# A change to a kernel

A Trainium2 kernel in Tile for eight cores. Each change is traced through the code before it is run; then its result is given, and at the end why.

## The inputs

From the reference program:

~~~python
D_MODEL = 1024
BATCH = 1
SEQ = 1024
DEPTH = 1
DEC_BATCH = 1
DEC_SEQ = 512
PAST_LEN = 128
M_HEADS = 4
M_HEAD_DIM = 256
M_WIDTH = M_HEADS * M_HEAD_DIM
M_CHUNK = 128
M_CONV = 3
A_PATTERNS = ((128, 1), (512, 4), (2048, 16))
N_GROUPS = 3
A_HEADS = 8
A_HEAD_DIM = 64
A_WIDTH = A_HEADS * A_HEAD_DIM
A_QBLOCK = 64
N_BUCKETS = 32
MAX_DISTANCE = 1024
EPS = 1e-6
N_BRANCHES = 2
IN_SPLITS = (2 * M_WIDTH, M_WIDTH, M_WIDTH, M_WIDTH, 2 * M_HEADS, 2 * M_HEADS,
             3 * N_GROUPS * A_WIDTH, A_WIDTH, N_BRANCHES * D_MODEL)
IN_COLS = sum(IN_SPLITS)
kernel_name = "hybrid_mlstm_dilated_attn_encoder"
_drawn_inputs = setup_float32
def setup_float32(seed: int = 0) -> dict:
    key = jax.random.key(0)
    ks = jax.random.split(key, 14)
    f32 = jnp.float32
    nrm = lambda k_, shape: jax.random.normal(k_, shape, f32)
    return {
        "x_prompt": nrm(ks[0], (BATCH, SEQ, D_MODEL)),
        "x_sample": nrm(ks[1], (DEC_BATCH, DEC_SEQ, D_MODEL)),
        "pre_norm_w": 1.0 + 0.1 * nrm(ks[2], (DEPTH, D_MODEL)),
        "w_in": nrm(ks[3], (DEPTH, D_MODEL, IN_COLS)) * D_MODEL ** -0.5,
        "m_conv_w": nrm(ks[4], (DEPTH, M_CONV, 2 * M_WIDTH)) * M_CONV ** -0.5,
        "m_conv_b": 0.01 * nrm(ks[5], (DEPTH, 2 * M_WIDTH)),
        "m_igate_b": 0.1 * nrm(ks[6], (DEPTH, 2, M_HEADS)),
        "m_fgate_b": jnp.linspace(3.0, 6.0, M_HEADS, dtype=f32)[None, None, :] + 0.1 * nrm(ks[7], (DEPTH, 2, M_HEADS)),
        "m_head_norm_w": 1.0 + 0.1 * nrm(ks[8], (DEPTH, M_HEADS, M_HEAD_DIM)),
        "w_proj_m": nrm(ks[9], (DEPTH, M_WIDTH, D_MODEL)) * M_WIDTH ** -0.5,
        "w_proj_a": nrm(ks[10], (DEPTH, A_WIDTH, D_MODEL)) * A_WIDTH ** -0.5,
        "w_out": nrm(ks[11], (DEPTH, D_MODEL, D_MODEL)) * D_MODEL ** -0.5,
        "post_norm_w": 1.0 + 0.1 * nrm(ks[12], (DEPTH, D_MODEL)),
        "rel_bias_table": 0.5 * nrm(ks[13], (N_BUCKETS, N_GROUPS, A_HEADS)),
    }
def setup_float32(seed=0):
    import zlib
    import numpy as np
    out = dict(_drawn_inputs(seed))
    spreads = {}
    factors = {'m_conv_b': 8.0, 'm_igate_b': 42.989}
    for name, (base, spread) in spreads.items():
        noise = np.random.default_rng([zlib.crc32(name.encode()), seed]).standard_normal(out[name].shape)
        drawn = base * np.exp(spread * noise) if base else spread * noise
        out[name] = __import__('jax').numpy.asarray(drawn.astype(out[name].dtype))
    for name, factor in factors.items():
        out[name] = (out[name] * factor).astype(out[name].dtype)
    return out
def setup_inputs():
    return {k: jnp.asarray(v).astype(jnp.bfloat16) for k, v in setup_float32(0).items()}
~~~

## The kernel

This version passes the check below. Parts that the changes do not touch are left out, as marked.

~~~python
import functools
import math
import ml_dtypes
import numpy as np
import concourse.bass as bass
from concourse import mybir
from concourse.kernels.custom_comms.operand import DstId, remote_transfer
from concourse.libnrt import PhysicalAddress, get_dma_mask_from_physical, logical_to_physical_core_id
from concourse.masks import make_identity
F32 = mybir.dt.float32
BF = mybir.dt.bfloat16
AF = mybir.ActivationFunctionType
ALU = mybir.AluOpType
AX = mybir.AxisListType
NEG = -1.0e30
EPS = 1e-6
RG = [list(range(8))]
def input_shard_spec():
    return {}
def _bucket(rel):
    nb, exact, md = 16, 8, 1024
    n = np.abs(rel)
    large = exact + (np.log(np.maximum(n, 1) / exact) / math.log(md / exact) * (nb - exact)).astype(np.int32)
    large = np.minimum(large, nb - 1)
    return (rel > 0).astype(np.int32) * nb + np.where(n < exact, n, large)
BT = [(0, -64, 1, 1), (0, 64, 1, 1), (1, 0, 1, 4), (1, -128, 1, 4), (1, 128, 1, 4), (2, 0, 2, 16), (2, 0, 4, 16)]
def _onehot():
    oh = np.zeros((33, 7 * 256), np.float32)
    for i, (g, shift, sp, dil) in enumerate(BT):
        for u in range(255):
            d = 127 - u + shift
            if d % sp == 0 and abs(d // sp) <= 64:
                oh[int(_bucket(np.array(d // sp * dil))), i * 256 + u] = 1.0
            else:
                oh[32, i * 256 + u] = NEG
    return oh
BQ_TYPES = (0, 1, 2, 4, 3, 2, 5, 6)
@functools.cache
def _pair_plan(slot):
    phys = [logical_to_physical_core_id(lg, slot, trn_type="TRN2") for lg in range(128)]
    out = {}
    for lg, ps in enumerate(phys):
        pd = phys[lg ^ 1]
        out[ps] = (pd, get_dma_mask_from_physical(ps, pd))
    return out
def sl(base, n, st):
    return slice(base, base + (n - 1) * st + 1, st)
def kernel(tc, ins, outs):
    nc = tc.nc
    pid = nc.partition_id()
    hd = pid // 2
# ... lines 52 to 55 left out
    with es:
        P = es.enter_context(tc.sbuf_pool(name="sb", bufs=1))
        R1 = es.enter_context(tc.sbuf_pool(name="r1", bufs=1))
        R2 = es.enter_context(tc.sbuf_pool(name="r2", bufs=1))
        W2 = es.enter_context(tc.sbuf_pool(name="wk", bufs=2))
        PS = es.enter_context(tc.psum_pool(name="ps", bufs=1))
        def psum(tag, shape=(128, 512), dt=F32, bufs=None):
            return PS.tile(list(shape), dt, tag=tag, bufs=bufs, name="ps_" + tag)
# ... lines 64 to 67 left out
        x3 = [R2.tile([128, 4, 1024], BF, name=f"x3_{g}", offset=8192 * g) for g in range(3)]
        def loadx(g):
            src = (xp[0, 512 * g:512 * g + 512, :] if g < 2 else xs_[0, :, :]).rearrange("(b p) d -> p b d", p=128)
            for b in range(4):
                nc.sync.dma_start(out=x3[g][:, b, :], in_=src[:, b, :])
        loadx(0)
        wvm = P.tile([128, 8, 132], BF, name="wvm")
        nc.sync.dma_start(out=wvm[:, :, 0:128], in_=wk[:, :, bass.ds(pid * 128 + 2048, 128)])
        wif = P.tile([128, 8, 16], BF, name="wif")
        nc.sync.dma_start(out=wif[:], in_=wk[:, :, 5120:5136])
        loadx(1)
        wqm = P.tile([128, 8, 2, 128], BF, name="wqm", tag="wqm")
# ... lines 80 to 83 left out
        wqkA = P.tile([128, 8, 6, 64], BF, name="wqkA", tag="wqkA")
# ... lines 85 to 87 left out
        wvA = P.tile([128, 8, 4, 64], BF, name="wvA", tag="wvA")
        for i, c0 in enumerate((9744, 5136 + 6 * 512, 5136 + 7 * 512, 5136 + 8 * 512)):
            nc.sync.dma_start(out=wvA[:, :, i, :], in_=wk[:, :, bass.ds(pid * 64 + c0, 64)])
        wgo = P.tile([128, 8, 4, 128], BF, name="wgo", tag="wgo")
        for i, c0 in enumerate((3072, 4096, 10256, 11280)):
            nc.sync.dma_start(out=wgo[:, :, i, :], in_=wk[:, :, bass.ds(pid * 128 + c0, 128)])
        prewb = P.tile([128, 8], BF, name="prewb")
# ... lines 95 to 108 left out
        ident = P.tile([128, 128], BF, name="ident")
        nc.scalar.dma_start(out=ident[:], in_=identd[:, :])
        cstf = P.tile([128, 3, 128], F32, name="cstf")
        nc.scalar.dma_start(out=cstf[:].rearrange("p a b -> p (a b)"), in_=cstd[:, :])
        identf = cstf[:, 2, :]
        Jm = P.tile([128, 4, 128], BF, name="Jm")
        nc.scalar.dma_start(out=Jm[:].rearrange("p a b -> p (a b)"), in_=cb3d[:, :])
        J = Jm[:, 0, :]
        mask = Jm[:, 1:3, :]
        S2 = Jm[:, 3, 0:64]
        nhalf = P.tile([128, 16], F32, name="nhalf")
        nc.gpsimd.memset(nhalf[:], -0.5)
        prew = P.tile([128, 8], F32, name="prew")
        nc.vector.tensor_copy(prew[:], prewb[:])
        qkT = P.tile([65, 6, 1536], BF, name="qkT", tag="qkT")
# ... lines 124 to 126 left out
        xT = R1.tile([128, 8, 1536], BF, name="xT", offset=0)
        ss = P.tile([128, 12], F32, name="ss")
        rst = P.tile([128, 12], F32, name="rst")
        vaug = P.tile([128, 12, 130], BF, name="vaug")
        nc.gpsimd.memset(vaug[:, :, 128:130], 1.0)
        IFt = P.tile([128, 12, 4], F32, name="IFt")
        gb = P.tile([128, 4], F32, name="gb")
        cw = P.tile([128, 6], F32, name="cw")
        cb = P.tile([128, 2], F32, name="cb")
        ones1 = P.tile([1, 128], F32, name="ones1")
        onesc = P.tile([128, 1], F32, name="onesc")
        OFF = (1, 513, 1027)
        pre = P.tile([128, 2, 1540], BF, name="pre", tag="pre")
        c1 = P.tile([128, 2, 1536], BF, name="c1", tag="c1")
        def proj(wt, g, M=128):
            ps = acc()
            for k in range(8):
                nc.tensor.matmul(ps[0:M, :], lhsT=wt(k), rhs=xT[:, k, g * 512:(g + 1) * 512], start=k == 0, stop=k == 7)
            return ps
        def xnorm(g):
            for b in range(4):
                t = 4 * g + b
                jk = W2.tile([128, 1024], BF, name="junk", tag="tf", bufs=3)
                if b % 2 == 0:
                    nc.scalar.activation(jk[:], x3[g][:, b, :], AF.Square, accum_out=ss[:, t:t + 1])
                else:
                    nc.vector.tensor_tensor_reduce(jk[:], x3[g][:, b, :], x3[g][:, b, :], 1.0, 0.0, ALU.mult, ALU.add, ss[:, t:t + 1])
                nc.gpsimd.tensor_scalar(rst[:, t:t + 1], ss[:, t:t + 1], 1.0 / 1024, EPS, ALU.mult, ALU.add)
                nc.gpsimd.tensor_tensor(rst[:, t:t + 1], rst[:, t:t + 1], nhalf[:, 0:1], ALU.pow)
                nc.vector.tensor_scalar(x3[g][:, b, :], x3[g][:, b, :], rst[:, t:t + 1], None, ALU.mult)
            for k in range(8):
                ps = gen((128, 4, 128), BF)
                for b in range(4):
                    nc.tensor.transpose(ps[:, b, :], x3[g][:, b, k * 128:(k + 1) * 128], ident[:])
                o = xT[:, k, g * 512:(g + 1) * 512]
                i_ = ps[:].rearrange("p a b -> p (a b)")
                if k % 2 == 0:
                    nc.vector.tensor_scalar(o, i_, prew[:, k:k + 1], None, ALU.mult)
                else:
                    nc.scalar.activation(o, i_, AF.Identity, scale=prew[:, k:k + 1])
        def vif(g):
            for t0, n in ((4 * g, 3), (4 * g + 3, 1)):
                ps = acc((128, 3, 132))
                for j in range(n):
                    t = t0 + j
                    for k in range(8):
                        nc.tensor.matmul(ps[:, j, :], lhsT=xT[:, k, t * 128:(t + 1) * 128], rhs=wvm[:, k, :], start=k == 0, stop=k == 7)
                nc.scalar.copy(vaug[:, t0:t0 + n, 0:128], ps[:, 0:n, 0:128])
                nc.vector.tensor_tensor(IFt[:, t0:t0 + n, :], ps[:, 0:n, 128:132], gb[:].unsqueeze(1).to_broadcast([128, n, 4]), ALU.add)
        def qkm(g):
            for i in range(2):
                ps = proj(lambda k: wqm[:, k, i, :], g)
                nc.vector.tensor_copy(pre[:, i, OFF[g]:OFF[g] + 512], ps[:])
                nc.scalar.activation(c1[:, i, g * 512:(g + 1) * 512], ps[:], AF.Identity, scale=cw[:, 2 + i:3 + i], bias=cb[:, i:i + 1])
        xnorm(0)
        gbb = P.tile([128, 4], BF, name="gbb")
        nc.gpsimd.dma_start(out=gbb[:, 0:2], in_=ins["m_igate_b"][0, :, bass.ds(hd, 1)].rearrange("a b -> (a b)").partition_broadcast(128))
        nc.gpsimd.dma_start(out=gbb[:, 2:4], in_=ins["m_fgate_b"][0, :, bass.ds(hd, 1)].rearrange("a b -> (a b)").partition_broadcast(128))
        cwb = P.tile([128, 2, 3], BF, name="cwb")
        cbb = P.tile([128, 2], BF, name="cbb")
        for t in range(2):
            nc.gpsimd.dma_start(out=cwb[:, t, :], in_=ins["m_conv_w"][0, :, bass.ds(pid * 128 + t * 1024, 128)].rearrange("j p -> p j"))
            nc.gpsimd.dma_start(out=cbb[:, t:t + 1], in_=ins["m_conv_b"][0, bass.ds(pid * 128 + t * 1024, 128)].unsqueeze(1))
        tab = P.tile([33, 3], BF, name="tab")
        nc.vector.memset(tab[32:33, :], 1.0)
        nc.gpsimd.dma_start(out=tab[0:32, :], in_=ins["rel_bias_table"][:, :, bass.ds(pid, 1)])
        hwb = P.tile([128, 1], BF, name="hwb")
        nc.gpsimd.dma_start(out=hwb[:], in_=ins["m_head_norm_w"][0, :, :].rearrange("h e -> (h e)")[bass.ds(pid * 128, 128)].unsqueeze(1))
        nc.scalar.dma_start(out=kT[64:65, :, :].rearrange("p a b -> p (a b)"), in_=oned[:, :])
        for t_, b_ in ((gb, gbb), (cb, cbb)):
            nc.gpsimd.tensor_copy(t_[:], b_[:])
        ohd = nc.inline_tensor(_onehot().astype(ml_dtypes.bfloat16), name="ohd")
        ohb = P.tile([33, 1792], BF, name="ohb", tag="ohb")
        nc.scalar.dma_start(out=ohb[:], in_=ohd[:, :])
        nc.gpsimd.tensor_copy(cw[:].rearrange("p (b a) -> p a b", a=2), cwb[:])
        nc.gpsimd.memset(pre[:, :, 0:1], 0.0)
        nc.gpsimd.memset(pre[:, :, 1025:1027], 0.0)
        nc.gpsimd.memset(pre[:, :, 1539:1540], 0.0)
# ... lines 205 to 212 left out
        nc.gpsimd.memset(ones1[:], 1.0)
        nc.gpsimd.memset(onesc[:], 1.0)
        hw = P.tile([128, 1], F32, name="hw")
        nc.gpsimd.tensor_scalar(hw[:], hwb[:], 0.25, None, ALU.mult)
        qkx = [P.tile([128, 2, 1536], BF, name=f"qkx{i}", tag=f"qkx{i}") for i in range(2)]
        mine, oth = qkx
        for i in (1, 0):
            for s0, n, o in ((0, 1024, 1), (1024, 512, 1027)):
                t0 = W2.tile([128, 1024], BF, name="cv0", tag="tf", bufs=3)
                t2 = W2.tile([128, 1024], BF, name="cv2", tag="tf", bufs=3)
                nc.vector.tensor_scalar(t0[:, 0:n], pre[:, i, o - 1:o - 1 + n], cw[:, i:i + 1], None, ALU.mult)
                nc.vector.tensor_scalar(t2[:, 0:n], pre[:, i, o + 1:o + 1 + n], cw[:, 4 + i:5 + i], None, ALU.mult)
                nc.vector.tensor_tensor(t0[:, 0:n], t0[:, 0:n], c1[:, i, s0:s0 + n], ALU.add)
                nc.vector.tensor_tensor(t0[:, 0:n], t0[:, 0:n], t2[:, 0:n], ALU.add)
                nc.scalar.activation(mine[:, i, s0:s0 + n], t0[:, 0:n], AF.Silu)
        with tc.collective(replica_groups=RG, shared_outs=[oth[:]], sems=2) as cc:
            passed = cc.remote_sem_update_broadcast(cc.sems[1]).ins
            same = _pair_plan(0) == _pair_plan(1)
            for arm in tc.SwitchCoreId([mybir.EngineType.Pool], n=128 if same else 512):
                pd, em = _pair_plan(arm.node_id_4 & 1)[arm.pa.phys]
                pa = PhysicalAddress.from_phys(pd)
                cc.remote_dma_fused([remote_transfer(dst_ids=[DstId(rid=pa.rid, pnc=pa.pnc)], dma_engine_mask=em,
                                                     remote_sem=cc.sems[0].sem, src=mine[:].rearrange("p a b -> p (a b)"),
                                                     dst=oth[:].rearrange("p a b -> p (a b)"))])
            cc.wait_inc(cc.sems[0], 16, acquire=[oth[:]])
            cc.wait_inc(cc.sems[1], passed.remote_sem_inc(), acquire=[oth[:]])
        LI = P.tile([128, 64], F32, name="LI")
        LF = P.tile([128, 64], F32, name="LF")
# ... lines 241 to 244 left out
        ab = P.tile([128, 2, 12], F32, name="ab")
# ... lines 246 to 254 left out
        Bc = P.tile([128, 64], F32, name="Bc")
        nc.vector.tensor_copy(Bc[:], psb[:, 0:64])
        A = P.tile([128, 64], F32, name="A")
# ... lines 258 to 260 left out
        Ar = P.tile([64, 128], F32, name="Ar")
        nc.vector.tensor_copy(Ar[:], psr[:])
        G = P.tile([64, 128], F32, name="G")
        nc.vector.tensor_tensor_scan(G[0:32, :], Ar[0:32, :], Ar[0:32, :], -3e38, ALU.max, ALU.max)
        nc.vector.tensor_tensor_scan(G[32:64, ::-1], Ar[32:64, ::-1], Ar[32:64, ::-1], -3e38, ALU.max, ALU.max)
        Gl = P.tile([64, 1], F32, name="Gl")
# ... lines 267 to 271 left out
        gl = P.tile([1, 2, 64], F32, name="gl")
        nc.vector.tensor_copy(gl[:], psl[0:1, :, :])
        mn = P.tile([1, 64], F32, name="mn")
        mr = P.tile([1, 2, 64], F32, name="mr")
# ... lines 276 to 287 left out
        mb = P.tile([128, 2, 64], F32, name="mb")
        nc.vector.tensor_copy(mb[:].rearrange("p a b -> p (a b)"), psm[:, 0:128])
        mc = P.tile([64, 1], F32, name="mc")
        nc.vector.tensor_copy(mc[:], psm[0:64, 128:129])
        M = P.tile([64, 128], F32, name="M")
        nc.vector.tensor_scalar(M[:], G[:], mc[:], None, ALU.max)
        NW = P.tile([128, 128], BF, name="NW")
# ... lines 295 to 298 left out
        ex = P.tile([128, 4, 64], F32, name="ex")
# ... lines 300 to 307 left out
        A16 = P.tile([128, 64], F32, name="A16")
        nc.vector.tensor_scalar(A16[:], A[:], -LN16, None, ALU.add)
        vu = P.tile([128, 12, 2, 130], BF, name="vu", tag="vu")
# ... lines 311 to 314 left out
        E = R2.tile([128, 12, 2, 128], BF, name="E", offset=9728)
# ... lines 316 to 330 left out
        frd = nc.dram_tensor("frd", [2048], BF)
        frow = P.tile([1, 1792], BF, name="frow", tag="pre")
# ... lines 333 to 337 left out
        Bf = P.tile([128, 7, 128], BF, name="Bf")
        nc.scalar.dma_start(out=Bf[:], in_=bass.AP(tensor=frd, offset=0, ap=[[1, 128], [256, 7], [1, 128]]))
        BQ = P.tile([128, 8, 128], BF, name="BQ")
# ... lines 341 to 346 left out
        mg = P.tile([128, 36], BF, name="mg")
        colinfo = []
        maxq = []
        def maxitem(*a):
            maxq.append((len(colinfo), *a))
            colinfo.append((a[1], a[2], a[0]))
        def domax(col, g, qb, st, kb, n, b0):
            ps = gen((128, 256))
            nc.tensor.matmul(ps[:, 0:n], lhsT=qT[0:64, g, sl(qb, 128, st)], rhs=kT[0:64, g, sl(kb, n, st)], start=True, stop=True)
            jk = W2.tile([128, 256], BF, name="mxj")
            nc.vector.tensor_tensor_reduce(jk[:, 0:n], ps[:, 0:n], BQf[:, b0:b0 + n], 1.0, -3e38, ALU.add, ALU.max, mg[:, col:col + 1])
# ... lines 358 to 373 left out
        def maxrows(rg):
            t0 = rg * 512
            prev = None
            for g in range(3):
                ps = gen()
                for c, (base, st, cg) in enumerate(colinfo):
                    if cg != g or (base >= 1024) != (rg == 2):
                        continue
                    last = base + 127 * st
                    if last < t0 or base >= t0 + 512:
                        continue
                    i0 = 0 if base >= t0 else (t0 - base + st - 1) // st
                    i1 = min(128, (t0 + 511 - base) // st + 1)
                    nc.tensor.matmul(ps[0:1, sl(base + i0 * st - t0, i1 - i0, st)], lhsT=mg[:, c:c + 1], rhs=ident[:, i0:i1], start=True, stop=True)
                cur = W2.tile([1, 512], BF, name="mrow", tag="to")
                if prev is None:
                    nc.scalar.copy(cur[:], ps[0:1, :])
                else:
                    nc.vector.tensor_tensor(cur[:], ps[0:1, :], prev[:], ALU.max)
                prev = cur
            nc.vector.tensor_scalar(qT[64:65, :, t0:t0 + 512], prev[:].unsqueeze(1).to_broadcast([1, 3, 512]), -1.0, None, ALU.mult)
        vt = []
        vidx = {}
        def addv(key, base, st, n):
            vidx[key] = len(vt)
            vt.append((key[0], base, st, n))
# ... lines 400 to 412 left out
        NV = len(vt)
        V = R2.tile([128, NV, 128], BF, name="V", offset=0)
        nc.gpsimd.memset(V[:, :, 64:128], 1.0)
        azs = P.tile([64, 1536], BF, name="azs", tag="azs")
        v0T = P.tile([64, 1536], BF, name="v0T", tag="c1")
        def azv(g):
            cs = slice(g * 512, (g + 1) * 512)
            ps = proj(lambda k: wvA[:, k, 0:2, :].rearrange("p a b -> p (a b)"), g)
            nc.scalar.copy(v0T[:, cs], ps[64:128, :])
            ta = W2.tile([64, 512], BF, name="ta", tag="ta")
            nc.scalar.activation(ta[:], ps[0:64, :], AF.Tanh, scale=0.5)
            nc.vector.scalar_tensor_tensor(azs[:, cs], ta[:], 1.0, ps[0:64, :], ALU.add, ALU.mult)
        g0full = [i for i in range(NV) if vt[i][0] == 0 and vt[i][3] == 128]
        g0half = [i for i in range(NV) if vt[i][0] == 0 and vt[i][3] == 64]
        def vevac(ids, rows, ps):
            j = 0
            while j < len(ids):
                e = j + 1
                while e < len(ids) and ids[e] == ids[e - 1] + 1:
                    e += 1
                nc.vector.tensor_copy(V[0:rows, ids[j]:ids[e - 1] + 1, 0:64], ps[0:rows, j:e, :])
                j = e
        def g0v():
            for ids, rows in ((g0full, 128), (g0half, 64)):
                ps = gen((128, 16, 64), BF)
                for j, i in enumerate(ids):
                    nc.tensor.transpose(ps[0:rows, j, :], v0T[:, sl(vt[i][1], rows, 1)], ident[0:64, 0:64])
                vevac(ids, rows, ps)
        rest = [i for i in range(NV) if vt[i][0] > 0]
        def vrest(a):
            ids = rest[a:a + 8]
            ps = acc((128, 8, 64))
            for j, i in enumerate(ids):
                g, base, st, n = vt[i]
                for k in range(8):
                    nc.tensor.matmul(ps[:, j, :], lhsT=xT[:, k, sl(base, n, st)], rhs=wvA[:, k, 1 + g, :], start=k == 0, stop=k == 7)
            vevac(ids, 128, ps)
        qc = lambda kk, cs: qkx[kk][:, 0, cs]
        kc = lambda kk, cs: qkx[kk][:, 1, cs]
        kt = R2.tile([128, 12, 2, 128], BF, name="kt", offset=9728 + 6144)
# ... lines 453 to 459 left out
        Pm = P.tile([128, 12, 2, 128], BF, name="Pm")
        for c4 in range(3):
# ... lines 462 to 467 left out
            sc = W2.tile([128, 4, 128], BF, name="sc", tag="to")
# ... lines 469 to 471 left out
        hsum = P.tile([128, 12, 128], F32, name="hsum")
        hss = P.tile([128, 12], F32, name="hss")
        written = set()
        C32, Cb = {}, {}
        def step(cpair, first, last):
            nm = W2.tile([128, 2, 130], F32, name="nm")
            for d, c in enumerate(cpair):
                col = 32 * d + c
                cs = slice(c * 128, (c + 1) * 128)
                ps = hmp((128, 2, 130))
                nc.tensor.matmul(ps[:, 0, :], lhsT=Pm[:, c, d, :], rhs=vaug[:, c, :], start=True, stop=True)
                if first:
                    nc.scalar.copy(nm[:, d, :], ps[:, 0, :])
                else:
                    for j in range(2):
                        nc.tensor.matmul(ps[:, 1, :], lhsT=qc(j, cs), rhs=Cb[d][:, j, :], start=j == 0, stop=j == 1)
                    wc = W2.tile([128, 130], F32, name="wc")
                    nc.scalar.activation(wc[:], ps[:, 1, :], AF.Copy, scale=ex[:, 3, col:col + 1])
                    nc.vector.tensor_tensor(nm[:, d, :], ps[:, 0, :], wc[:], ALU.add)
                if not last:
                    pc = hmp((128, 2, 130))
                    for j in range(2):
                        nc.tensor.matmul(pc[:, j, :], lhsT=kt[:, c, j, :], rhs=vu[:, c, d, :], start=True, stop=True)
                    cn = W2.tile([128, 2, 130], F32, name=f"C{d}")
                    cbn = W2.tile([128, 2, 130], BF, name=f"Cb{d}")
                    if first:
                        nc.vector.tensor_copy(cn[:], pc[:])
                    else:
                        nc.vector.scalar_tensor_tensor(cn[:], C32[d][:], ex[:, 1, col:col + 1], pc[:], ALU.mult, ALU.add)
                    nc.scalar.copy(cbn[:], cn[:])
                    C32[d], Cb[d] = cn, cbn
            f_, b_ = cpair
            thr = ex[:, 2, sl(f_, 2, 32 + b_ - f_)]
            rd = W2.tile([128, 2], F32, name="rd")
            nc.vector.scalar_tensor_tensor(rd[:], nm[:, :, 128], -1.0, thr, ALU.mult, ALU.max)
            nc.vector.tensor_tensor(rd[:], nm[:, :, 128], rd[:], ALU.max)
            nc.vector.reciprocal(rd[:], rd[:])
            for d, c in enumerate(cpair):
                if c not in written:
                    nc.vector.tensor_scalar(hsum[:, c, :], nm[:, d, 0:128], rd[:, d:d + 1], None, ALU.mult)
                    written.add(c)
                else:
                    nc.vector.scalar_tensor_tensor(hsum[:, c, :], nm[:, d, 0:128], rd[:, d:d + 1], hsum[:, c, :], ALU.mult, ALU.add)
                    jk = W2.tile([128, 128], BF, name="hjunk")
                    nc.scalar.activation(jk[:], hsum[:, c, :], AF.Square, accum_out=hss[:, c:c + 1])
        steps = [((c0 + s_, c0 + n - 1 - s_), s_ == 0, s_ == n - 1) for c0, n in ((0, 8), (8, 4)) for s_ in range(n)]
        GT = [P.tile([128, 8, 2, 128], BF, name="GTp"), P.tile([128, 8, 2, 64], BF, name="GTs")]
        YA = P.tile([64, 8, 192], BF, name="YA", tag="YA")
        def slotview(t, g):
            return t[:, 4 * g:4 * g + 4, 0:128] if g < 2 else t[:, :, 128:192]
        def pv_(ap, g):
            return ap.rearrange("p (a b) -> p a b", a=4 if g < 2 else 8)
        po = {}
        kq = []
        def kmajor(*a):
            kq.append((dokm, a))
        def dokm(batch, rows, bts):
# ... lines 529 to 534 left out
            pt = W2.tile([128, 4, 128], BF, name="pt", bufs=3)
# ... lines 536 to 544 left out
        def openpo(rgs):
            for rg in rgs:
                po[rg] = pop()
                startset.add(rg)
        def closepo(rgs):
            for g in rgs:
                rd = W2.tile([64, 512], F32, name="ard", tag="tf", bufs=3)
                nc.vector.reciprocal(rd[:], po[g][64:128, :])
                yt = W2.tile([64, 512], BF, name="ayt", tag="ta")
                nc.vector.scalar_tensor_tensor(yt[:], po[g][0:64, :], 0.5, rd[:], ALU.mult, ALU.mult)
                nc.vector.tensor_tensor(slotview(YA, g), pv_(yt[:], g), pv_(azs[:, g * 512:(g + 1) * 512], g), ALU.mult)
        for s0, n in ((0, 1024), (1024, 512)):
# ... lines 557 to 580 left out
            kq.append((closepo, (rgs,)))
        def exch(dst, src, pat, rep):
            with tc.collective(replica_groups=RG, shared_outs=[dst], sems=1) as cc:
                (rv,) = cc.sems
                inc = cc.remote_dma_broadcast_einops(dst, src, remote_sem=rv, **{("repeat" if rep else "rearrange"): pat})
                cc.wait_inc(rv, inc, acquire=[dst])
        oz = P.tile([128, 1536], BF, name="oz", tag="pre")
        YM = P.tile([128, 8, 192], BF, name="YM", tag="wqm")
        YMr = P.tile([128, 8, 192], BF, name="YMr", tag="ohb")
        def ozu(g):
            cs = slice(g * 512, (g + 1) * 512)
            ps = proj(lambda k: wgo[:, k, 0, :], g)
            to = W2.tile([128, 512], BF, name="to")
            nc.scalar.activation(to[:], ps[:], AF.Tanh, scale=0.5)
            nc.vector.tensor_scalar(to[:], to[:], 1.0, hw[:], ALU.add, ALU.mult)
            ps = proj(lambda k: wgo[:, k, 1, :], g)
            tz = W2.tile([128, 512], BF, name="tz")
            nc.scalar.activation(tz[:], ps[:], AF.Tanh, scale=0.5)
            nc.vector.scalar_tensor_tensor(tz[:], tz[:], 1.0, ps[:], ALU.add, ALU.mult)
            nc.vector.tensor_tensor(oz[:, cs], to[:], tz[:], ALU.mult)
        def hnorm(g):
            cs = slice(g * 512, (g + 1) * 512)
            ps = gen((128, 4, 128), BF)
            for j in range(4):
                c = 4 * g + j
                hn = W2.tile([128, 128], BF, name="hn")
                nc.vector.tensor_scalar(hn[:], hsum[:, c, :], hrs[:, c:c + 1], None, ALU.mult)
                nc.tensor.transpose(ps[:, j, :], hn[:], ident[:])
            nc.vector.tensor_tensor(slotview(YM, g), pv_(ps[:].rearrange("p a b -> p (a b)"), g), pv_(oz[:, cs], g), ALU.mult)
        fill = [lambda g=g: azv(g) for g in range(3)] + [g0v] + [lambda a=a: vrest(a) for a in range(0, len(rest), 8)]
        nfill = len(fill)
        for i, it in enumerate(maxq):
# ... lines 613 to 621 left out
        ki = 0
        for i, st_ in enumerate(steps):
            step(*st_)
            k1_ = min(len(kq), (i + 1) * len(kq) // 8)
            for f_, a_ in kq[ki:k1_]:
                f_(*a_)
            ki = k1_
            if i in (8, 9, 10):
                ozu(i - 8)
        YAr = P.tile([128, 8, 192], BF, name="YAr")
        exch(YAr[0:64, :, :], YA[:], "R p S f -> S p R f", False)
        nc.vector.tensor_copy(YAr[64:128, 0:8:2, :], YAr[0:64, 1:8:2, :])
        hsa = P.tile([128, 8, 12], F32, name="hsa")
        exch(hsa[:], hss[:], "R p f -> S p R f", True)
        hrs = P.tile([128, 12], F32, name="hrs")
        nc.vector.tensor_reduce(hrs[:], hsa[:, bass.ds(hd * 2, 2), :].rearrange("p a c -> p c a"), AX.X, ALU.add)
        nc.gpsimd.tensor_scalar(hrs[:], hrs[:], 1.0 / 256, EPS, ALU.mult, ALU.add)
        nc.gpsimd.tensor_tensor(hrs[:], hrs[:], nhalf[:, 0:12], ALU.pow)
        GR = [R2.tile([128, 8, 2, 128], BF, name="GRp", offset=0), R2.tile([128, 8, 2, 64], BF, name="GRs", offset=4096)]
        wpa = P.tile([128, 4, 1024], BF, name="wpa", tag="wqkA")
        nc.sync.dma_start(out=wpa[:], in_=ins["w_proj_a"][0, :, :].rearrange("(r p) d -> p r d", p=128))
        wpm = P.tile([128, 8, 1024], BF, name="wpm", tag="qkT")
        nc.sync.dma_start(out=wpm[:], in_=ins["w_proj_m"][0, :, :].rearrange("(r p) d -> p r d", p=128))
        fin = P.tile([128, 3, 1024], BF, name="fin", tag="vu")
        xo, xo2, pw = fin[:, 0, :], fin[0:64, 1, :], fin[:, 2, :]
        nc.sync.dma_start(out=xo, in_=xp[0, bass.ds(pid * 128, 128), :])
        nc.sync.dma_start(out=xo2, in_=xs_[0, bass.ds(pid * 64, 64), :])
        nc.sync.dma_start(out=pw, in_=ins["post_norm_w"][0, :].partition_broadcast(128))
        def gates(g):
            t = GT[0] if g < 2 else GT[1]
            for i in range(2):
                ps = proj(lambda k: wgo[:, k, 2 + i, :], g)
                dst = t[:, 4 * g:4 * g + 4, i, :] if g < 2 else t[:, :, i, :]
                nc.scalar.activation(dst, pv_(ps[:], g), AF.Tanh, scale=0.5)
        mg2 = [P.tile([128, 8, n], BF, name=f"mg2_{n}", tag="YA" if n == 128 else "mg2") for n in (128, 64)]
        pas = [P.tile([128, 8, n], BF, name=f"pas_{n}", tag="azs" if n == 128 else "pas") for n in (128, 64)]
        def pa(pi, t0, n):
            per = 512 // n
            for j0 in range(0, 8, per):
                ps = acc((128, per, n))
                for j in range(j0, j0 + per):
                    for r in range(4):
                        nc.tensor.matmul(ps[:, j - j0, :], lhsT=wpa[:, r, j * 128:(j + 1) * 128], rhs=YAr[:, 2 * r, t0:t0 + n], start=r == 0, stop=r == 3)
                nc.vector.scalar_tensor_tensor(pas[pi][:, j0:j0 + per, :], GR[pi][:, j0:j0 + per, 1, :], 1.0, ps[:], ALU.add, ALU.mult)
        def pm(pi, t0, n):
            per = 512 // n
            for j0 in range(0, 8, per):
                ps = acc((128, per, n))
                for j in range(j0, j0 + per):
                    for r in range(8):
                        nc.tensor.matmul(ps[:, j - j0, :], lhsT=wpm[:, r, j * 128:(j + 1) * 128], rhs=YMr[:, r, t0:t0 + n], start=r == 0, stop=r == 7)
                tm = W2.tile([128, per, n], BF, name="tm", tag="tz")
                nc.vector.scalar_tensor_tensor(tm[:], GR[pi][:, j0:j0 + per, 0, :], 1.0, ps[:], ALU.add, ALU.mult)
                nc.vector.tensor_tensor(mg2[pi][:, j0:j0 + per, :], tm[:], pas[pi][:, j0:j0 + per, :], ALU.add)
        def wout(pi, n, xr, yt):
            pss = []
            fs = W2.tile([128, 2], F32, name="fs")
            for hf in range(2):
                ps = pop()
                for j in range(8):
                    nc.tensor.matmul(ps[0:n, :], lhsT=mg2[pi][:, j, :], rhs=wo[:, j, hf * 512:(hf + 1) * 512], start=j == 0, stop=j == 7)
                jk = W2.tile([128, 512], BF, name="fjunk", tag="ta")
                nc.scalar.activation(jk[0:n, :], ps[0:n, :], AF.Square, accum_out=fs[0:n, hf:hf + 1])
                pss.append(ps)
            rs = W2.tile([128, 1], F32, name="frs")
            nc.vector.tensor_tensor(rs[0:n, :], fs[0:n, 0:1], fs[0:n, 1:2], ALU.add)
            nc.vector.tensor_scalar(rs[0:n, :], rs[0:n, :], 1.0 / 1024, 4 * EPS, ALU.mult, ALU.add)
            nc.gpsimd.tensor_tensor(rs[0:n, :], rs[0:n, :], nhalf[0:n, 0:1], ALU.pow)
            for hf in range(2):
                cs = slice(hf * 512, (hf + 1) * 512)
                tf = W2.tile([128, 512], F32, name="tf", tag="tf", bufs=3)
                nc.vector.scalar_tensor_tensor(tf[0:n, :], pss[hf][0:n, :], rs[0:n, :], pw[0:n, cs], ALU.mult, ALU.mult)
                nc.vector.tensor_tensor(yt[:, cs], tf[0:n, :], xr[:, cs], ALU.add)
        yo = P.tile([128, 1024], BF, name="yo", tag="qkx1")
        yo2 = P.tile([64, 1024], BF, name="yo2", tag="qkx0")
        ya = R2.tile([128, 8, 1024], BF, name="ya", offset=6144)
        ya2 = P.tile([64, 8, 1024], BF, name="ya2", tag="qkT")
        gates(0)
        gates(1)
        for g in range(3):
            hnorm(g)
        exch(YMr[:], YM[:], "R p S f -> S p R f", False)
        gx = lambda pi: exch(GR[pi][:].rearrange("p s a b -> p s (a b)"), GT[pi][:].rearrange("p s a b -> p s (a b)"), "R p S f -> S p R f", False)
        gx(0)
        gates(2)
        gx(1)
        wo = R1.tile([128, 8, 1024], BF, name="wo", offset=0)
        nc.sync.dma_start(out=wo[:], in_=ins["w_out"][0, :, :].rearrange("(r p) d -> p r d", p=128))
        pa(0, 0, 128)
        pa(1, 128, 64)
        pm(0, 0, 128)
        wout(0, 128, xo, yo)
        exch(ya[:], yo[:], "R p f -> S p R f", True)
        nc.sync.dma_start(out=outs[0][0, :, :].rearrange("(r p) f -> p r f", p=128), in_=ya[:])
        pm(1, 128, 64)
        wout(1, 64, xo2, yo2)
        exch(ya2[:], yo2[:], "R p f -> S p R f", True)
        nc.scalar.dma_start(out=outs[1][0, :, :].rearrange("(r p) f -> p r f", p=64), in_=ya2[:])
~~~

## The check

Each version is built for the chip and then run in the instruction-level simulator with its race detector on. The run must end, and the outputs must be finite and agree with the reference within bounds. A version can fail by a data race, a semaphore race, a deadlock, NaN or inf, wrong values, a read of memory that it has not written, or a refusal by the build. The simulator fills memory that was never written with NaN and refuses most reads of bytes that still belong to an earlier tile. Tile gives a tile its slot at its first write; tiles of one tag take their slots in the order in which the code first writes them, while other ready work may be reordered; a deadlock over slots is found when the kernel is built. The race detector takes semaphore waits and drains, with what follows from them, as order. Queue order serves between TensorE's matmuls and transposes, except in the row-tile case below; on another engine it does not order a compute instruction's write after an earlier compute instruction's read, whatever the distance. It also counts as data races, when nothing orders them, two engines on one PSUM bank and 32-partition quadrant, reads included; two matmuls from different row tiles of one tiling mode into one bank and quadrant; and two Pool instructions in which different Q7 cores both read or both write the same 16 partitions, the cores being counted from each operand's start partition. A wait on an engine's compute instruction covers its earlier compute instructions. Most reads of SBUF or PSUM bytes last written under another tensor's name are refused, padding included.

## Change 1, to the kernel above

~~~diff
--- before.py
+++ after.py
@@ -42,6 +42,15 @@
     for lg, ps in enumerate(phys):
         pd = phys[lg ^ 1]
         out[ps] = (pd, get_dma_mask_from_physical(ps, pd))
+    return out
+@functools.cache
+def _gather_plan(slot):
+    phys = [logical_to_physical_core_id(lg, slot, trn_type="TRN2") for lg in range(128)]
+    out = {}
+    for lg, ps in enumerate(phys):
+        first = lg - lg % 8
+        masks = [get_dma_mask_from_physical(phys[first + r], phys[first]) for r in range(8)]
+        out[ps] = (lg % 8, phys[first], masks[lg % 8], sum(bin(m).count("1") for m in masks))
     return out
 def sl(base, n, st):
     return slice(base, base + (n - 1) * st + 1, st)
@@ -130,9 +139,6 @@
         vaug = P.tile([128, 12, 130], BF, name="vaug")
         nc.gpsimd.memset(vaug[:, :, 128:130], 1.0)
         IFt = P.tile([128, 12, 4], F32, name="IFt")
-        gb = P.tile([128, 4], F32, name="gb")
-        cw = P.tile([128, 6], F32, name="cw")
-        cb = P.tile([128, 2], F32, name="cb")
         ones1 = P.tile([1, 128], F32, name="ones1")
         onesc = P.tile([128, 1], F32, name="onesc")
         OFF = (1, 513, 1027)
@@ -144,16 +150,19 @@
                 nc.tensor.matmul(ps[0:M, :], lhsT=wt(k), rhs=xT[:, k, g * 512:(g + 1) * 512], start=k == 0, stop=k == 7)
             return ps
         def xnorm(g):
-            for b in range(4):
-                t = 4 * g + b
-                jk = W2.tile([128, 1024], BF, name="junk", tag="tf", bufs=3)
-                if b % 2 == 0:
-                    nc.scalar.activation(jk[:], x3[g][:, b, :], AF.Square, accum_out=ss[:, t:t + 1])
-                else:
-                    nc.vector.tensor_tensor_reduce(jk[:], x3[g][:, b, :], x3[g][:, b, :], 1.0, 0.0, ALU.mult, ALU.add, ss[:, t:t + 1])
-                nc.gpsimd.tensor_scalar(rst[:, t:t + 1], ss[:, t:t + 1], 1.0 / 1024, EPS, ALU.mult, ALU.add)
-                nc.gpsimd.tensor_tensor(rst[:, t:t + 1], rst[:, t:t + 1], nhalf[:, 0:1], ALU.pow)
-                nc.vector.tensor_scalar(x3[g][:, b, :], x3[g][:, b, :], rst[:, t:t + 1], None, ALU.mult)
+            for h2 in range(2):
+                ts = slice(4 * g + 2 * h2, 4 * g + 2 * h2 + 2)
+                for b in (2 * h2, 2 * h2 + 1):
+                    t = 4 * g + b
+                    jk = W2.tile([128, 1024], BF, name="junk", tag="tf", bufs=3)
+                    if b % 2 == 0:
+                        nc.scalar.activation(jk[:], x3[g][:, b, :], AF.Square, accum_out=ss[:, t:t + 1])
+                    else:
+                        nc.vector.tensor_tensor_reduce(jk[:], x3[g][:, b, :], x3[g][:, b, :], 1.0, 0.0, ALU.mult, ALU.add, ss[:, t:t + 1])
+                nc.gpsimd.tensor_scalar(rst[:, ts], ss[:, ts], 1.0 / 1024, EPS, ALU.mult, ALU.add)
+                nc.gpsimd.tensor_tensor(rst[:, ts], rst[:, ts], nhalf[:, 0:2], ALU.pow)
+                for b in (2 * h2, 2 * h2 + 1):
+                    nc.vector.tensor_scalar(x3[g][:, b, :], x3[g][:, b, :], rst[:, 4 * g + b:4 * g + b + 1], None, ALU.mult)
             for k in range(8):
                 ps = gen((128, 4, 128), BF)
                 for b in range(4):
@@ -172,33 +181,30 @@
                     for k in range(8):
                         nc.tensor.matmul(ps[:, j, :], lhsT=xT[:, k, t * 128:(t + 1) * 128], rhs=wvm[:, k, :], start=k == 0, stop=k == 7)
                 nc.scalar.copy(vaug[:, t0:t0 + n, 0:128], ps[:, 0:n, 0:128])
-                nc.vector.tensor_tensor(IFt[:, t0:t0 + n, :], ps[:, 0:n, 128:132], gb[:].unsqueeze(1).to_broadcast([128, n, 4]), ALU.add)
+                nc.vector.tensor_tensor(IFt[:, t0:t0 + n, :], ps[:, 0:n, 128:132], gbb[:].unsqueeze(1).to_broadcast([128, n, 4]), ALU.add)
         def qkm(g):
             for i in range(2):
                 ps = proj(lambda k: wqm[:, k, i, :], g)
                 nc.vector.tensor_copy(pre[:, i, OFF[g]:OFF[g] + 512], ps[:])
-                nc.scalar.activation(c1[:, i, g * 512:(g + 1) * 512], ps[:], AF.Identity, scale=cw[:, 2 + i:3 + i], bias=cb[:, i:i + 1])
+                nc.scalar.activation(c1[:, i, g * 512:(g + 1) * 512], ps[:], AF.Identity, scale=cw[:, i, 1:2], bias=cb[:, i:i + 1])
         xnorm(0)
         gbb = P.tile([128, 4], BF, name="gbb")
+        cw = P.tile([128, 2, 3], F32, name="cw")
+        cb = P.tile([128, 2], F32, name="cb")
         nc.gpsimd.dma_start(out=gbb[:, 0:2], in_=ins["m_igate_b"][0, :, bass.ds(hd, 1)].rearrange("a b -> (a b)").partition_broadcast(128))
         nc.gpsimd.dma_start(out=gbb[:, 2:4], in_=ins["m_fgate_b"][0, :, bass.ds(hd, 1)].rearrange("a b -> (a b)").partition_broadcast(128))
-        cwb = P.tile([128, 2, 3], BF, name="cwb")
-        cbb = P.tile([128, 2], BF, name="cbb")
         for t in range(2):
-            nc.gpsimd.dma_start(out=cwb[:, t, :], in_=ins["m_conv_w"][0, :, bass.ds(pid * 128 + t * 1024, 128)].rearrange("j p -> p j"))
-            nc.gpsimd.dma_start(out=cbb[:, t:t + 1], in_=ins["m_conv_b"][0, bass.ds(pid * 128 + t * 1024, 128)].unsqueeze(1))
+            nc.gpsimd.dma_start(out=cw[:, t, :], in_=ins["m_conv_w"][0, :, bass.ds(pid * 128 + t * 1024, 128)].rearrange("j p -> p j"))
+            nc.gpsimd.dma_start(out=cb[:, t:t + 1], in_=ins["m_conv_b"][0, bass.ds(pid * 128 + t * 1024, 128)].unsqueeze(1))
         tab = P.tile([33, 3], BF, name="tab")
         nc.vector.memset(tab[32:33, :], 1.0)
         nc.gpsimd.dma_start(out=tab[0:32, :], in_=ins["rel_bias_table"][:, :, bass.ds(pid, 1)])
-        hwb = P.tile([128, 1], BF, name="hwb")
-        nc.gpsimd.dma_start(out=hwb[:], in_=ins["m_head_norm_w"][0, :, :].rearrange("h e -> (h e)")[bass.ds(pid * 128, 128)].unsqueeze(1))
+        hw = P.tile([128, 1], F32, name="hw")
+        nc.gpsimd.dma_start(out=hw[:], in_=ins["m_head_norm_w"][0, :, :].rearrange("h e -> (h e)")[bass.ds(pid * 128, 128)].unsqueeze(1))
         nc.scalar.dma_start(out=kT[64:65, :, :].rearrange("p a b -> p (a b)"), in_=oned[:, :])
-        for t_, b_ in ((gb, gbb), (cb, cbb)):
-            nc.gpsimd.tensor_copy(t_[:], b_[:])
         ohd = nc.inline_tensor(_onehot().astype(ml_dtypes.bfloat16), name="ohd")
         ohb = P.tile([33, 1792], BF, name="ohb", tag="ohb")
         nc.scalar.dma_start(out=ohb[:], in_=ohd[:, :])
-        nc.gpsimd.tensor_copy(cw[:].rearrange("p (b a) -> p a b", a=2), cwb[:])
         nc.gpsimd.memset(pre[:, :, 0:1], 0.0)
         nc.gpsimd.memset(pre[:, :, 1025:1027], 0.0)
         nc.gpsimd.memset(pre[:, :, 1539:1540], 0.0)
@@ -212,16 +218,14 @@
         qkm(2)
         nc.gpsimd.memset(ones1[:], 1.0)
         nc.gpsimd.memset(onesc[:], 1.0)
-        hw = P.tile([128, 1], F32, name="hw")
-        nc.gpsimd.tensor_scalar(hw[:], hwb[:], 0.25, None, ALU.mult)
         qkx = [P.tile([128, 2, 1536], BF, name=f"qkx{i}", tag=f"qkx{i}") for i in range(2)]
         mine, oth = qkx
         for i in (1, 0):
             for s0, n, o in ((0, 1024, 1), (1024, 512, 1027)):
                 t0 = W2.tile([128, 1024], BF, name="cv0", tag="tf", bufs=3)
                 t2 = W2.tile([128, 1024], BF, name="cv2", tag="tf", bufs=3)
-                nc.vector.tensor_scalar(t0[:, 0:n], pre[:, i, o - 1:o - 1 + n], cw[:, i:i + 1], None, ALU.mult)
-                nc.vector.tensor_scalar(t2[:, 0:n], pre[:, i, o + 1:o + 1 + n], cw[:, 4 + i:5 + i], None, ALU.mult)
+                nc.vector.tensor_scalar(t0[:, 0:n], pre[:, i, o - 1:o - 1 + n], cw[:, i, 0:1], None, ALU.mult)
+                nc.vector.tensor_scalar(t2[:, 0:n], pre[:, i, o + 1:o + 1 + n], cw[:, i, 2:3], None, ALU.mult)
                 nc.vector.tensor_tensor(t0[:, 0:n], t0[:, 0:n], c1[:, i, s0:s0 + n], ALU.add)
                 nc.vector.tensor_tensor(t0[:, 0:n], t0[:, 0:n], t2[:, 0:n], ALU.add)
                 nc.scalar.activation(mine[:, i, s0:s0 + n], t0[:, 0:n], AF.Silu)
@@ -470,7 +474,7 @@
             for d in range(2):
                 nc.vector.tensor_tensor(Pm[:, c4 * 4:c4 * 4 + 4, d, :], sc[:], E[:, c4 * 4:c4 * 4 + 4, d, :], ALU.mult)
         hsum = P.tile([128, 12, 128], F32, name="hsum")
-        hss = P.tile([128, 12], F32, name="hss")
+        hss = [P.tile([128, n], F32, name=f"hss{n}") for n in (8, 4)]
         written = set()
         C32, Cb = {}, {}
         def step(cpair, first, last):
@@ -513,7 +517,7 @@
                 else:
                     nc.vector.scalar_tensor_tensor(hsum[:, c, :], nm[:, d, 0:128], rd[:, d:d + 1], hsum[:, c, :], ALU.mult, ALU.add)
                     jk = W2.tile([128, 128], BF, name="hjunk")
-                    nc.scalar.activation(jk[:], hsum[:, c, :], AF.Square, accum_out=hss[:, c:c + 1])
+                    nc.scalar.activation(jk[:], hsum[:, c, :], AF.Square, accum_out=hss[c // 8][:, c % 8:c % 8 + 1])
         steps = [((c0 + s_, c0 + n - 1 - s_), s_ == 0, s_ == n - 1) for c0, n in ((0, 8), (8, 4)) for s_ in range(n)]
         GT = [P.tile([128, 8, 2, 128], BF, name="GTp"), P.tile([128, 8, 2, 64], BF, name="GTs")]
         YA = P.tile([64, 8, 192], BF, name="YA", tag="YA")
@@ -549,7 +553,8 @@
         def closepo(rgs):
             for g in rgs:
                 rd = W2.tile([64, 512], F32, name="ard", tag="tf", bufs=3)
-                nc.vector.reciprocal(rd[:], po[g][64:128, :])
+                for q_ in range(4):
+                    nc.vector.reciprocal(rd[:, q_ * 128:(q_ + 1) * 128], po[g][64:128, q_ * 128:(q_ + 1) * 128])
                 yt = W2.tile([64, 512], BF, name="ayt", tag="ta")
                 nc.vector.scalar_tensor_tensor(yt[:], po[g][0:64, :], 0.5, rd[:], ALU.mult, ALU.mult)
                 nc.vector.tensor_tensor(slotview(YA, g), pv_(yt[:], g), pv_(azs[:, g * 512:(g + 1) * 512], g), ALU.mult)
@@ -585,8 +590,7 @@
                 inc = cc.remote_dma_broadcast_einops(dst, src, remote_sem=rv, **{("repeat" if rep else "rearrange"): pat})
                 cc.wait_inc(rv, inc, acquire=[dst])
         oz = P.tile([128, 1536], BF, name="oz", tag="pre")
-        YM = P.tile([128, 8, 192], BF, name="YM", tag="wqm")
-        YMr = P.tile([128, 8, 192], BF, name="YMr", tag="ohb")
+        YM = [P.tile([128, 8, 128], BF, name="YMp", tag="wqm"), P.tile([128, 8, 64], BF, name="YMs", tag="ohb")]
         def ozu(g):
             cs = slice(g * 512, (g + 1) * 512)
             ps = proj(lambda k: wgo[:, k, 0, :], g)
@@ -598,6 +602,7 @@
             nc.scalar.activation(tz[:], ps[:], AF.Tanh, scale=0.5)
             nc.vector.scalar_tensor_tensor(tz[:], tz[:], 1.0, ps[:], ALU.add, ALU.mult)
             nc.vector.tensor_tensor(oz[:, cs], to[:], tz[:], ALU.mult)
+        YMv = lambda g: YM[0][:, 4 * g:4 * g + 4, :] if g < 2 else YM[1][:]
         def hnorm(g):
             cs = slice(g * 512, (g + 1) * 512)
             ps = gen((128, 4, 128), BF)
@@ -606,7 +611,7 @@
                 hn = W2.tile([128, 128], BF, name="hn")
                 nc.vector.tensor_scalar(hn[:], hsum[:, c, :], hrs[:, c:c + 1], None, ALU.mult)
                 nc.tensor.transpose(ps[:, j, :], hn[:], ident[:])
-            nc.vector.tensor_tensor(slotview(YM, g), pv_(ps[:].rearrange("p a b -> p (a b)"), g), pv_(oz[:, cs], g), ALU.mult)
+            nc.vector.tensor_tensor(YMv(g), pv_(ps[:].rearrange("p a b -> p (a b)"), g), pv_(oz[:, cs], g), ALU.mult)
         fill = [lambda g=g: azv(g) for g in range(3)] + [g0v] + [lambda a=a: vrest(a) for a in range(0, len(rest), 8)]
         nfill = len(fill)
         for i, it in enumerate(maxq):
@@ -619,24 +624,6 @@
         while fill:
             fill.pop(0)()
         maxrows(2)
-        ki = 0
-        for i, st_ in enumerate(steps):
-            step(*st_)
-            k1_ = min(len(kq), (i + 1) * len(kq) // 8)
-            for f_, a_ in kq[ki:k1_]:
-                f_(*a_)
-            ki = k1_
-            if i in (8, 9, 10):
-                ozu(i - 8)
-        YAr = P.tile([128, 8, 192], BF, name="YAr")
-        exch(YAr[0:64, :, :], YA[:], "R p S f -> S p R f", False)
-        nc.vector.tensor_copy(YAr[64:128, 0:8:2, :], YAr[0:64, 1:8:2, :])
-        hsa = P.tile([128, 8, 12], F32, name="hsa")
-        exch(hsa[:], hss[:], "R p f -> S p R f", True)
-        hrs = P.tile([128, 12], F32, name="hrs")
-        nc.vector.tensor_reduce(hrs[:], hsa[:, bass.ds(hd * 2, 2), :].rearrange("p a c -> p c a"), AX.X, ALU.add)
-        nc.gpsimd.tensor_scalar(hrs[:], hrs[:], 1.0 / 256, EPS, ALU.mult, ALU.add)
-        nc.gpsimd.tensor_tensor(hrs[:], hrs[:], nhalf[:, 0:12], ALU.pow)
         GR = [R2.tile([128, 8, 2, 128], BF, name="GRp", offset=0), R2.tile([128, 8, 2, 64], BF, name="GRs", offset=4096)]
         wpa = P.tile([128, 4, 1024], BF, name="wpa", tag="wqkA")
         nc.sync.dma_start(out=wpa[:], in_=ins["w_proj_a"][0, :, :].rearrange("(r p) d -> p r d", p=128))
@@ -669,7 +656,7 @@
                 ps = acc((128, per, n))
                 for j in range(j0, j0 + per):
                     for r in range(8):
-                        nc.tensor.matmul(ps[:, j - j0, :], lhsT=wpm[:, r, j * 128:(j + 1) * 128], rhs=YMr[:, r, t0:t0 + n], start=r == 0, stop=r == 7)
+                        nc.tensor.matmul(ps[:, j - j0, :], lhsT=wpm[:, r, j * 128:(j + 1) * 128], rhs=YMr[pi][:, r, :], start=r == 0, stop=r == 7)
                 tm = W2.tile([128, per, n], BF, name="tm", tag="tz")
                 nc.vector.scalar_tensor_tensor(tm[:], GR[pi][:, j0:j0 + per, 0, :], 1.0, ps[:], ALU.add, ALU.mult)
                 nc.vector.tensor_tensor(mg2[pi][:, j0:j0 + per, :], tm[:], pas[pi][:, j0:j0 + per, :], ALU.add)
@@ -687,33 +674,78 @@
             nc.vector.tensor_tensor(rs[0:n, :], fs[0:n, 0:1], fs[0:n, 1:2], ALU.add)
             nc.vector.tensor_scalar(rs[0:n, :], rs[0:n, :], 1.0 / 1024, 4 * EPS, ALU.mult, ALU.add)
             nc.gpsimd.tensor_tensor(rs[0:n, :], rs[0:n, :], nhalf[0:n, 0:1], ALU.pow)
-            for hf in range(2):
-                cs = slice(hf * 512, (hf + 1) * 512)
-                tf = W2.tile([128, 512], F32, name="tf", tag="tf", bufs=3)
-                nc.vector.scalar_tensor_tensor(tf[0:n, :], pss[hf][0:n, :], rs[0:n, :], pw[0:n, cs], ALU.mult, ALU.mult)
-                nc.vector.tensor_tensor(yt[:, cs], tf[0:n, :], xr[:, cs], ALU.add)
+            t0_ = W2.tile([128, 512], BF, name="tf0", tag="to")
+            t1_ = W2.tile([128, 512], BF, name="tf1", tag="to")
+            nc.scalar.activation(t0_[0:n, :], pss[0][0:n, :], AF.Copy, scale=rs[0:n, :])
+            nc.vector.scalar_tensor_tensor(t1_[0:n, :], pss[1][0:n, :], rs[0:n, :], pw[0:n, 512:1024], ALU.mult, ALU.mult)
+            nc.vector.tensor_tensor(yt[:, 512:1024], t1_[0:n, :], xr[:, 512:1024], ALU.add)
+            nc.vector.tensor_tensor(t0_[0:n, :], t0_[0:n, :], pw[0:n, 0:512], ALU.mult)
+            nc.vector.tensor_tensor(yt[:, 0:512], t0_[0:n, :], xr[:, 0:512], ALU.add)
         yo = P.tile([128, 1024], BF, name="yo", tag="qkx1")
         yo2 = P.tile([64, 1024], BF, name="yo2", tag="qkx0")
         ya = R2.tile([128, 8, 1024], BF, name="ya", offset=6144)
         ya2 = P.tile([64, 8, 1024], BF, name="ya2", tag="qkT")
-        gates(0)
-        gates(1)
-        for g in range(3):
-            hnorm(g)
-        exch(YMr[:], YM[:], "R p S f -> S p R f", False)
+        def gather0(dst, src):
+            same = _gather_plan(0) == _gather_plan(1)
+            with tc.collective(replica_groups=RG, shared_outs=[dst], sems=2) as cc:
+                passed = cc.remote_sem_update_broadcast(cc.sems[1]).ins
+                for arm in tc.SwitchCoreId([mybir.EngineType.Pool], n=128 if same else 512):
+                    rank, pd, em, tot = _gather_plan(arm.node_id_4 & 1)[arm.pa.phys]
+                    pa_ = PhysicalAddress.from_phys(pd)
+                    cc.remote_dma_fused([remote_transfer(dst_ids=[DstId(rid=pa_.rid, pnc=pa_.pnc)], dma_engine_mask=em,
+                                                         remote_sem=cc.sems[0].sem, src=src, dst=dst[:, rank, :])])
+                    if rank == 0:
+                        cc.wait_inc(cc.sems[0], tot, acquire=[dst])
+                cc.wait_inc(cc.sems[1], passed.remote_sem_inc(), acquire=[dst])
+        hsa = [P.tile([128, 8, n], F32, name=f"hsa{n}") for n in (8, 4)]
+        hrs = P.tile([128, 12], F32, name="hrs")
+        YAr = P.tile([128, 8, 192], BF, name="YAr")
+        YMr = [P.tile([128, 8, n], BF, name=f"YMr{n}", tag=f"YMr{n}") for n in (128, 64)]
         gx = lambda pi: exch(GR[pi][:].rearrange("p s a b -> p s (a b)"), GT[pi][:].rearrange("p s a b -> p s (a b)"), "R p S f -> S p R f", False)
+        ymx = lambda pi: exch(YMr[pi][:], YM[pi][:], "R p S f -> S p R f", False)
+        def hsx(pi):
+            cs = slice(0, 8) if pi == 0 else slice(8, 12)
+            exch(hsa[pi][:], hss[pi][:], "R p f -> S p R f", True)
+            nc.vector.tensor_reduce(hrs[:, cs], hsa[pi][:, bass.ds(hd * 2, 2), :].rearrange("p a c -> p c a"), AX.X, ALU.add)
+            nc.gpsimd.tensor_scalar(hrs[:, cs], hrs[:, cs], 16.0 / 256, 16 * EPS, ALU.mult, ALU.add)
+            nc.gpsimd.tensor_tensor(hrs[:, cs], hrs[:, cs], nhalf[:, 0:8 if pi == 0 else 4], ALU.pow)
+        def yax():
+            exch(YAr[0:64, :, :], YA[:], "R p S f -> S p R f", False)
+            nc.vector.tensor_copy(YAr[64:128, 0:8:2, :], YAr[0:64, 1:8:2, :])
+        ki = 0
+        fills = {0: lambda: ozu(0), 1: lambda: ozu(1), 2: lambda: gates(0), 4: lambda: gates(1), 6: lambda: ozu(2)}
+        for i in range(8):
+            step(*steps[i])
+            k1_ = min(len(kq), (i + 1) * len(kq) // 8)
+            for f_, a_ in kq[ki:k1_]:
+                f_(*a_)
+            ki = k1_
+            if i in fills:
+                fills[i]()
         gx(0)
+        hsx(0)
+        yax()
+        step(*steps[8])
+        step(*steps[9])
+        hnorm(0)
+        hnorm(1)
+        ymx(0)
         gates(2)
-        gx(1)
         wo = R1.tile([128, 8, 1024], BF, name="wo", offset=0)
         nc.sync.dma_start(out=wo[:], in_=ins["w_out"][0, :, :].rearrange("(r p) d -> p r d", p=128))
+        step(*steps[10])
+        step(*steps[11])
+        hsx(1)
+        gx(1)
         pa(0, 0, 128)
+        pm(0, 0, 128)
+        hnorm(2)
+        ymx(1)
         pa(1, 128, 64)
-        pm(0, 0, 128)
         wout(0, 128, xo, yo)
-        exch(ya[:], yo[:], "R p f -> S p R f", True)
+        pm(1, 128, 64)
+        gather0(ya[:], yo[:])
         nc.sync.dma_start(out=outs[0][0, :, :].rearrange("(r p) f -> p r f", p=128), in_=ya[:])
-        pm(1, 128, 64)
         wout(1, 64, xo2, yo2)
-        exch(ya2[:], yo2[:], "R p f -> S p R f", True)
+        gather0(ya2[:], yo2[:])
         nc.scalar.dma_start(out=outs[1][0, :, :].rearrange("(r p) f -> p r f", p=64), in_=ya2[:])
~~~

### Trace

1. Hunks, in order.
- `_gather_plan`: new cached table giving rank, root core, engine mask and the summed mask bits of eight senders.
- `gb`, `cw`, `cb` declarations move. `gb`, `cwb`, `cbb`, `hwb` disappear.
- `xnorm`: statistics handled in pairs of columns of `ss` and `rst`.
- `vif`, `qkm`, the convolution: read `gbb`, and `cw[:, i, j]`.
- DMAs land directly in F32 `cw`, `cb`, `hw`. The 0.25 on `hw` goes.
- `hss` becomes two tiles, 8 and 4 columns.
- `closepo`: the reciprocal runs in four pieces.
- `YM`, `YMr` become pairs. `YMp` takes tag `wqm`, `YMs` takes `ohb`, `YMr128/64` are new.
- The step loop and its exchanges move below the weight loads and are interleaved with gates and norms.
- `wout`: the tail uses BF tiles of tag `to`.
- The last two exchanges become `gather0` into `ya` and `ya2`.

2. Small loads. `cw[:, t, :]`, `cb` and `hw` are F32, with bf16 sources, on `nc.gpsimd.dma_start`. A casting DMA is allowed only from GpSimd, as the Trainium skill's DMA page says, and these are issued there. Layout: the old `cw` column was `2*a + b`, with tap a and half b. Tap 1 of half i was column 2+i and is now `cw[:, i, 1:2]`; taps 0 and 2 match likewise. The `cw` and `cb` names are bound before any printed call of `qkm`. `gbb` is written by its two DMAs before `vif` can use it.

3. `xnorm`, g=0, h2=0: `ts` is 0:2, b=0 by ScalarE and b=1 by VectorE, then Pool on both columns, then scaling of blocks 0 and 1. The last trip, g=2, h2=1, gives 10:12. `nhalf[:, 0:2]` has the matching shape. Junk tiles rotate over three slots and nothing reads them. No fault.

4. Is the lost 0.25 restored? `hsx` computes `16.0 / 256 * sum + 16 * EPS` and raises it to -0.5, which is 0.25 times the old value. `hw` enters linearly through `oz`, so the product in `hnorm` is unchanged.

5. Split `hss`. Steps 0..7 pair chunks (0,7),(1,6),...,(7,0). A chunk reaches its second visit in steps 4..7, so `hss[0]` is complete before `hsx(0)`. Steps 8..11 pair (8,11),(9,10),(10,9),(11,8), and the second visits in steps 10 and 11 fill `hss[1]` at `c % 8` 0..3. `hsx(1)` follows step 11. `hrs` columns 0:8 and 8:12 are written before `hnorm(0)`/`hnorm(1)` and `hnorm(2)`.

6. Weight loads before the loop: `wpm` has tag `qkT`, while `domax`-style tiles `qT`, `kT` live under that tag and the queued score work may still read them in the loop (`dokm` is partly left out). Does this deadlock? A release depends on all accessors of the old tile, so the `wpm` DMA stays behind those reads. Those reads need nothing from `wpm`. `fin` on tag `vu` likewise waits for step 10, the last reader of `vu`; steps 8..10 need no sync-queue load. `wo`, behind them in the code, is needed only by `wout`. No cycle is printed.

7. Loop fills. At i=7, `k1_` is `len(kq)`, so all attention and `closepo` items are traced before `yax`. `ozu(0..2)` run at i=0,1,6; `oz` is complete before the first `hnorm`. `gates(0)` and `gates(1)` fill `GT[0]` at i=2 and 4 before `gx(0)`. `gates(2)` comes before `wo` replaces `xT`, and `gx(1)` afterwards. `GR[0]` covers R2 bytes 0..4095, over `V`, whose uses come earlier in the code.

8. Split `YM`. `YMp` needs 2048 bytes in a 4096-byte slot; `YMs` needs 1024 in a 3584-byte slot. `hnorm(0)` writes slots 0:4 and `hnorm(1)` 4:8, so `ymx(0)` sends a full tile. `pm(0)` and `pm(1)` follow their own exchanges. New `YMr` tags add 3072 bytes; the total cannot be formed here.

9. `wout`: `t0_` and `t1_` take both slots of `to` (1024 bytes each per partition). ScalarE reads `pss[0]`, VectorE reads `pss[1]`, two separate PSUM tiles, so no shared bank. Products and residual adds cover columns 512:1024, then 0:512 of `yt`. `closepo` pieces cover 0..511 by 128s. Both are complete.

10. `gather0`, senders. Each core sends `src` to `pd`, where `pd` is `phys[first]`, with destination `dst[:, rank, :]`. Rank 0 sends slice 0 to core 0, rank 3 sends slice 3 to core 0, rank 7 sends slice 7 to core 0. Every destination is the group's first core. The old `exch` with "R p f -> S p R f" placed all eight slices on every core S.

11. The count: rank 0 waits for `tot`, the sum of mask bits; the pair exchange waits for 16. These agree if a send increments once per masked engine and a pair's mask has 16 bits. The Trainium skill does not say how many bits these masks have, so this stays undecided and carries no verdict.

12. What do the other seven cores hold in `ya`? `if rank == 0:` guards the data wait. The remaining wait, on `cc.sems[1]`, counts flags from peers and carries no bytes. No compute instruction or DMA writes `ya` elsewhere in the printed code. Then `nc.sync.dma_start(out=outs[0]..., in_=ya[:])` stands outside the arms and runs on all eight cores.

13. Which bytes does that read on core 3? `ya` has 8*1024*2 = 16384 bytes at R2 offset 6144, so 6144..22527. `E` occupies 9728..15871 and `kt` 15872..22015 there, both written earlier on every core, and `x3` covered the range before. On core 3 those bytes were last written as `E` and `kt`. The store reads them as `ya`. `acquire=[dst]` orders accesses, but writes no data. The same holds for `ya2`: 16384 bytes per partition on tag `qkT`, last holding `wpm` (8*1024*2 = 16384 bytes), read on seven cores by the scalar-queue store.

14. Could core 0 be the only one whose output is compared? Even so, the store still executes on cores 1..7, and the read itself is refused. If it were not refused, outputs of those cores would hold finite leftovers, and comparing them would give wrong values.

15. Weighing. The certain finding is the unguarded store of `ya` on seven cores that receive nothing; it precedes the same fault with `ya2`. The mask count in step 11 is only a possibility, and the slot moves close. The forecast is a read refused because the bytes still belong to earlier tiles. The remaining doubt is whether a collective's `shared_outs` and `acquire` count as giving the tile its contents on cores with no incoming data, together with only core 0 being compared.

Verdict before the run: it reads memory that it has not written, or goes out of bounds (chance of passing: 30 in 100).

### Result

The version read memory that it had not written, or went out of bounds.

~~~text
concourse.bass_interp.WorkerFailure: Worker process crashed during simulation: 2 (exit code 1), 3 (exit code 1), 4 (exit code 1), 5 (exit code 1), 6 (exit code 1), 7 (exit code 1), 8 (exit code 1)
Worker 2 raised RuntimeError: Attempt to read data for sbuf tensor ya_1619 (id: 158) accessed memory that's potentially conflicting with
- x3_2_118 (line 77, id: 8)
- E_829 (line 319, id: 77)
- V_1037 (line 418, id: 82)
- kt_1041 (line 456, 
~~~

## Trying a fix

Steps 12 and 13 found it: the message names `ya` over bytes of `x3_2`, `E`, `V` and `kt`, and workers 2 to 8 are the seven receiving nothing. As every core stores `outs`, both final exchanges must deliver every slice everywhere; guarding the stores would leave seven outputs unwritten.

~~~diff
--- before.py
+++ after.py
@@ -745,7 +745,7 @@
         wout(0, 128, xo, yo)
         pm(1, 128, 64)
-        gather0(ya[:], yo[:])
+        exch(ya[:], yo[:], "R p f -> S p R f", True)
         nc.sync.dma_start(out=outs[0][0, :, :].rearrange("(r p) f -> p r f", p=128), in_=ya[:])
         wout(1, 64, xo2, yo2)
-        gather0(ya2[:], yo2[:])
+        exch(ya2[:], yo2[:], "R p f -> S p R f", True)
         nc.scalar.dma_start(out=outs[1][0, :, :].rearrange("(r p) f -> p r f", p=64), in_=ya2[:])
~~~

Each sender adds 2 on every receiver, so 16 announces eight landed slices and both stores wait for them. The interleaved steps, split tiles and new tail stay, and the mask total no longer matters. What remains is a fault that this read hid, in the reordered slots over R2 or in the values from the BF tail of `wout`; the slot order and the rescaling by 16 were recounted without a conflict, so a pass is likelier. Chance of passing: 77 in 100.

The patched version passed the check.

The run confirms that the read is gone once all slices reach every core; it was not run on a chip. The patch cures the fault and gives up the gather to the first core, leaving `gather0` and `_gather_plan` unused. "both final exchanges must deliver every slice everywhere" is more than the runs show: whether outputs beyond the first core's are compared stays open. The `ya2` line was not tested alone.

## Why change 1 failed

The deciding rule comes from the check: most reads of SBUF or PSUM bytes last written under another tensor's name are refused, and the store's read of `ya` is one of them. `acquire=[dst]` and `shared_outs` write no data. Before the change, `exch(ya[:], yo[:], "R p f -> S p R f", True)` protected the same output store, since it pushed all eight slices to every core.

On a chip the seven other cores would store finite leftovers as their output; the first core's data does not depend on them. If the first core's output alone counted, only the checker would object; no run shown settles that.

The trace in hindsight. The forecast was right. Steps 10, 12 and 13 decided it, in that all sends go to the first core, the store is unguarded, and 6144 to 22527 overlaps `E` and `kt`.

Step 11 is false in "rank 0 waits for `tot`": `cc.wait_inc` here only declares a count and executes nothing. Inside the arm `tot` is announced, and the store after the join waits for the largest total on every core, so step 12's "The remaining wait, on `cc.sems[1]`" is false too; the order this gives still carries no bytes to seven cores.

Step 13's "those bytes were last written as `E` and `kt`" is false in part: these two cover only 9728 to 22015 of the range, and the message adds `V` and `x3_2`. Its `ya2` fault is real by the code, but no run reached it alone; the patched version removes it together with the first.

Step 15's doubt about `shared_outs` and `acquire` is settled: the read is refused. Its other half, whether only core 0 is compared, stays open, because the patched version fills the outputs of all cores. The patched version no longer uses step 11's `tot`. Step 6 rested partly on left-out lines. Step 1 is false in that the declaration of `gb` moves: the diff deletes it, as the step's next sentence says, and `vif` reads `gbb` instead.

To carry over. When an all-to-all push becomes a gather to one core, check every later read of the destination on the cores that now receive nothing: waits and `acquire=` give order, not contents.
